# A change to a kernel

A Trainium2 kernel in raw Bass. Each change is traced through the code before it is run; then its result is given, and at the end why.

## The inputs

From the reference program:

~~~python
D_MODEL = 2048
BATCH = 1
SEQ = 256
DEPTH = 1
MIX_WIDTH = D_MODEL
DIFF_WIDTH = MIX_WIDTH // 2
SB_WIDTH = MIX_WIDTH - DIFF_WIDTH
DIFF_HEADS = 4
DIFF_QK_DIM = DIFF_WIDTH // (2 * DIFF_HEADS)
DIFF_V_DIM = 2 * DIFF_QK_DIM
SB_HEADS = 8
SB_HEAD_DIM = SB_WIDTH // SB_HEADS
D_FF = ((8 * D_MODEL // 3 + 255) // 256) * 256
ROPE_THETA = 500000.0
ROPE_DIM = DIFF_QK_DIM // 4
Q_BLOCK = 128
EPS = 1e-5
DIFF_QK_COLS = DIFF_HEADS * DIFF_QK_DIM
DIFF_V_COLS = DIFF_HEADS * DIFF_V_DIM
IN_COLS = 4 * DIFF_QK_COLS + DIFF_V_COLS + 3 * SB_WIDTH
kernel_name = "hybrid_diffattn_stickbreaking_macaron"
_drawn_inputs = setup_inputs
def setup_inputs(seed: int = 0) -> dict:
    key = jax.random.key(seed)
    ks = jax.random.split(key, 24)
    f32 = jnp.float32
    nrm = lambda k, shape, s: jax.random.normal(k, shape, f32) * s
    gain = lambda k, n: 1.0 + 0.01 * jax.random.normal(k, (DEPTH, n), f32)
    return {
        "x": jax.random.normal(ks[0], (BATCH, SEQ, D_MODEL), f32),
        "ffn1_norm": gain(ks[1], D_MODEL),
        "ffn1_w_gate": nrm(ks[2], (DEPTH, D_MODEL, D_FF), D_MODEL ** -0.5),
        "ffn1_w_up": nrm(ks[3], (DEPTH, D_MODEL, D_FF), D_MODEL ** -0.5),
        "ffn1_w_down": nrm(ks[4], (DEPTH, D_FF, D_MODEL), D_FF ** -0.5),
        "mix_norm": gain(ks[5], D_MODEL),
        "w_in": nrm(ks[6], (DEPTH, D_MODEL, IN_COLS), D_MODEL ** -0.5),
        "q_norm": gain(ks[7], DIFF_QK_DIM),
        "k_norm": gain(ks[8], DIFF_QK_DIM),
        "lambda_q1": nrm(ks[9], (DEPTH, DIFF_QK_DIM), 0.1),
        "lambda_k1": nrm(ks[10], (DEPTH, DIFF_QK_DIM), 0.1),
        "lambda_q2": nrm(ks[11], (DEPTH, DIFF_QK_DIM), 0.1),
        "lambda_k2": nrm(ks[12], (DEPTH, DIFF_QK_DIM), 0.1),
        "subln": gain(ks[13], DIFF_V_DIM),
        "w_out": nrm(ks[14], (DEPTH, MIX_WIDTH, D_MODEL), MIX_WIDTH ** -0.5),
        "ffn2_norm": gain(ks[15], D_MODEL),
        "ffn2_w_gate": nrm(ks[16], (DEPTH, D_MODEL, D_FF), D_MODEL ** -0.5),
        "ffn2_w_up": nrm(ks[17], (DEPTH, D_MODEL, D_FF), D_MODEL ** -0.5),
        "ffn2_w_down": nrm(ks[18], (DEPTH, D_FF, D_MODEL), D_FF ** -0.5),
        "final_norm": gain(ks[19], D_MODEL),
    }
def setup_inputs(seed=0):
    import zlib
    import numpy as np
    out = dict(_drawn_inputs(seed))
    spreads = {}
    factors = {'ffn1_norm': 8.0,
     'mix_norm': 5.838,
     'q_norm': 23.653,
     'k_norm': 23.969,
     'lambda_q1': 3.513,
     'subln': 64.0,
     'ffn2_norm': 44.51,
     'final_norm': 33.894,
     'lambda_q2': 6.841,
     'lambda_k2': 3.734}
    for name, (base, spread) in spreads.items():
        noise = np.random.default_rng([zlib.crc32(name.encode()), seed]).standard_normal(out[name].shape)
        drawn = base * np.exp(spread * noise) if base else spread * noise
        out[name] = __import__('jax').numpy.asarray(drawn.astype(out[name].dtype))
    for name, factor in factors.items():
        out[name] = (out[name] * factor).astype(out[name].dtype)
    return out
~~~

## The kernel

This version passes the check below. Parts that the changes do not touch are left out, as marked.

~~~python
from contextlib import ExitStack
import concourse.bass as bass
from concourse import mybir
F32 = mybir.dt.float32
F32R = mybir.dt.float32r
ALU = mybir.AluOpType
ACT = mybir.ActivationFunctionType
AX_X = mybir.AxisListType.X
P = 128
STRIP = 256
EPS = 1e-5
LAMBDA_INIT = 0.2
# ... lines 13 to 21 left out
def columns(table):
    at, out = 0, {}
    for name, n in table.items():
        out[name] = (at, at + n)
        at += n
    return out, at
def hybrid_layer(nc, x_t, params, consts, ffn1_gate, ffn1_up, ffn1_down, w_in, w_out,
# ... lines 29 to 31 left out
    T = x_t.shape[2]
    KB = D // P
    NS = D // STRIP
# ... lines 35 to 40 left out
    at = 0
    for n in (8, 8, FF // STRIP - 16):
        ff_parts.append((at, n))
        at += n
    def plan_ffn(gate, up, down, norm_in, norm_out):
        nonlocal s, g, r, part_at, moved_at
        for part, (f0, n) in enumerate(ff_parts):
            phases.append({"kind": "ffn_in", "s0": s, "g0": g, "bodies": n // 2, "kn": HALF_K, "f0": f0 // 2,
# ... lines 49 to 55 left out
            if last and norm_out == NORM_FINAL:
                phases.append({"kind": "residual", "bodies": NS // 2, "kn": n, **common})
                s, r = s + NS, r + NS
            else:
                common["last_moved"] = moved_at
                turns = last or (part == 1 and norm_out == NORM_FINAL)
                phases.append({"kind": "wide", "kn": HALF_K, "chunks": n // 2, "first": part == 0, "turns": turns,
# ... lines 63 to 67 left out
    phases.append({"kind": "mix", "s0": s, "bodies": 12, "kn": HALF_K})
    s += 24
    phases.append({"kind": "wide", "kn": HALF_K, "chunks": 4, "first": True, "turns": True, "moved": moved_at,
# ... lines 71 to 73 left out
    for n, ph in enumerate(phases):
        ph["after"] = phases[n - 1] if n else None
        ph["next_kn"] = phases[n + 1]["kn"] if n + 1 < len(phases) else None
    mix_s0 = next(ph["s0"] for ph in phases if ph["kind"] == "mix")
# ... lines 78 to 80 left out
    for p in range(2):
        for t in range(4):
            mix_strips.append(("diff_qk", 4 * p + t, (t * QK) // STRIP + p))
        for h in range(2):
            mix_strips.append(("diff_v", 2 * p + h, (4 * QK) // STRIP + 2 * p + h))
# ... lines 86 to 88 left out
    for kind, p in (("q", 0), ("k", 0), ("v", 0), ("q", 1), ("k", 1), ("v", 1),
                    ("q", 2), ("k", 2), ("q", 3), ("k", 3), ("v", 2), ("v", 3)):
        mix_strips.append(sb(kind, p))
    pe_steps = [(3, "norm", NORM_MIX), (4, "norm_spread", NORM_MIX)]
# ... lines 93 to 107 stand in the diff
    qk_bank = lambda n: 5 if n % 2 == 0 else 4
    banks_of = lambda step: str(qk_bank(step[1])) if step[0] == "qk_turn" else bank_sets[step[0]]
    order = [("norm", 0), ("rope", 0), ("x_turn", 0)] + [e[1:] for e in pe_steps]
    order += [("x_turn", 1), ("norm", NORM_FFN2), ("norm", NORM_FINAL), ("norm_spread", NORM_FINAL)]
    before = {}
    for n, step in enumerate(order):
        before[step] = {next(e for e in reversed(order[:n]) if b in banks_of(e))
                        for b in banks_of(step) if any(b in banks_of(e) for e in order[:n])}
    with ExitStack() as ctx:
        def sbuf(name, shape, dt=F32):
            return ctx.enter_context(nc.sbuf_tensor(name, [P, *shape], dt))
        def sem(name):
            return ctx.enter_context(nc.semaphore(name))
# ... lines 121 to 141 left out
        rest_gain = sbuf("rest_gain", [2])
        eps_mean = sbuf("eps_mean", [2, 2])
        subln_gain = sbuf("subln_gain", [2])
# ... lines 145 to 149 left out
        qk = sbuf("qk", [4, 2, T])
# ... lines 151 to 155 left out
        normed = sbuf("normed", [2, 2, T])
        silu_out = normed[:, :, :, :].rearrange("p t a n -> p t (a n)")
        h_blocks = h_split[:, :, :, :, :].rearrange("p (i s) k h t -> p i (s k) h t", s=2)
# ... lines 159 to 165 stand in the diff
        sum_weights = sbuf("sum_weights", [2, P], F32R)
        soft_split = sbuf("soft_split", [2, 2, 384], F32R)
        head_sq = sbuf("head_sq", [2, 4])
# ... lines 169 to 182 left out
        delta = [qk[:, 2 * i:2 * i + 2, :, :].rearrange("p h b n -> p h (b n)") for i in range(2)] + \
                [v[:, :, :, :].rearrange("p b h n -> p b (h n)"), flat(prob[:, 0:3, :], 0)]
        first_squares = [qk[:, st, :, :] for st in range(4)] + [head_out[:, h, :, :] for h in range(2)] + \
                        [squares[:, h, :, :] for h in range(2)]
        psum = ctx.enter_context(nc.psum_tensor("psum", [P, 8, 512], F32))
# ... lines 188 to 250 left out
        qk_normed = sem("qk_normed")
        qk_turned = sem("qk_turned")
        qk_ready = sem("qk_ready")
# ... lines 254 to 259 left out
        turned = sem("turned")
        turn_copied = sem("turn_copied")
        values_done = sem("values_done")
        out_squared = sem("out_squared")
# ... lines 264 to 269 stand in the diff
        diff_ready = sem("diff_ready")
        sb_scores_done = sem("sb_scores_done")
        sb_abs = sem("sb_abs")
        sb_z = sem("sb_z")
# ... lines 274 to 296 left out
        bank_freed = {
            "lambda": lambda n: (lam_exped, 1), "norm": lambda n: (norm_mean, n + 1),
            "norm_spread": lambda n: (norm_ready, 1), "rope": lambda n: (rope_ready, 1), "x_turn": lambda n: (res_done, 4 * n + 4), "qk_turn": lambda n: (qk_ready, n + 1),
            "scores": lambda n: (scored, n + 1),
            "turn": lambda n: (turn_copied, n + 1), "values": lambda n: (out_normed, n + 1),
# ... lines 302 to 337 left out
        def _(sp):
            moves = {}
            for ph in phases:
                source = weights_of(ph)
                def group_chunk(i, j):
                    c = 2 * ph["s0"] + 8 * i + j
                    sp.wait_ge(lo_made, 2 * c + 2 + 2 * (isinstance(c, int) and c == 6))
                    dst = w_raw[:, j % 4, :].rearrange("p (k n) -> p k n", n=2 * STRIP)
                    side_by_side = ph is phases[0] and isinstance(i, int) and i == 0
                    sp.dma_start(dst, source(i, j // 2 + 4 * (j % 2) if side_by_side else j)).then_inc(landed[j % 4], 16)
                def move_turned(count, quarters=4):
                    sp.wait_ge(hidden_32, count)
                    for q in range(quarters):
# ... lines 351 to 361 stand in the diff
                        group_chunk(i, j)
                        at_first = isinstance(i, int) and i == 0
                        if j == 5 and not at_first:
                            move_turned(ph["moved"] + i)
# ... lines 366 to 368 left out
                def wide_chunks(i):
                    for q in range(ph["chunks"]):
                        c = 2 * ph["s0"] + ph["chunks"] * i + q
                        sp.wait_ge(lo_made, 2 * c + 2)
                        dst = w_raw[:, c % 4, :].rearrange("p (k n) -> p k n", n=2 * STRIP)
                        sp.dma_start(dst, source(i, q)).then_inc(landed[c % 4], 16)
                        for count in moves.pop(c, ()):
                            move_turned(count, 3 if ph["g0"] is not None and ph["all_moved"] and count == ph["last_moved"] else 4)
                    if ph["turns"] and (i < 3 or ph["norm"] is None):
                        moves.setdefault(2 * ph["s0"] + ph["chunks"] * (i + 1) + 4, []).append(ph["moved"] + i + 1)
                def four_chunks(i):
                    for j in range(4):
                        c = 2 * ph["s0"] + 4 * i + j
                        sp.wait_ge(lo_made, 2 * c + 2)
                        if ph["kind"] == "mix" and 2 * i < WIDE:
                            dst = w_raw[:, j, :].rearrange("p (k s n) -> p k s n", s=2, n=STRIP)
                            for h, done in enumerate((wide_landed[j], landed[j])):
                                sp.dma_start(dst[:, :, h, :], source(i, j)(h)).then_inc(done, 16)
                            for count in moves.pop(c, ()):
                                move_turned(count)
# ... lines 389 to 394 stand in the diff
                    for i in range(ph["bodies"]):
                        four_chunks(i)
                elif ph is phases[0]:
                    for k in range(4):
                        sp.dma_start(x_res[:, k // 2, k % 2, :], x_t[:, k, :]).then_inc((x_landed if k % 2 else x_block_landed)[k // 2], 16)
                        for w in range(2):
                            dst = w_raw[:, w, :].rearrange("p (k n) -> p k n", n=2 * STRIP)
                            sp.dma_start(dst[:, k:k + 1, :], source(0, 4 * w)[:, k:k + 1, :]).then_inc(
                                landed[w] if k == 3 else piece_landed[2 * k + w], 16)
                    for j in range(2, 8, 2):
                        for st in range(j, j + 2):
                            sp.dma_start(x_res[:, st, :, :], x_t[:, 2 * st:2 * st + 2, :]).then_inc(x_landed[st], 16)
                        if j == 2:
                            dst = w_raw[:, 2, :].rearrange("p (k n) -> p k n", n=2 * STRIP)
                            for h, done in enumerate((half_landed, landed[2])):
                                sp.dma_start(dst[:, 2 * h:2 * h + 2, :], source(0, 1)[:, 2 * h:2 * h + 2, :]).then_inc(done, 16)
# ... lines 411 to 413 left out
                        if j == 2:
                            sp.dma_start(const_sb[:, 0:FIRST_CONSTS], consts[:, 0:FIRST_CONSTS]).then_inc(norm_consts_landed, 16)
                    sp.dma_start(const_sb[:, FIRST_CONSTS:], consts[:, FIRST_CONSTS:]).then_inc(consts_landed, 16)
                    with sp.Fori(1, ph["bodies"]) as i:
                        group_chunks(i)
                elif ph["kind"] == "ffn_in":
                    loop(sp, ph["bodies"], group_chunks, first=True)
# ... lines 421 to 425 left out
                elif ph["kind"] == "residual":
                    loop(sp, ph["bodies"], four_chunks)
            for n, (lo, hi) in enumerate(OUT_PARTS):
                if n % 2 == 0:
                    sp.wait_ge(out_ready, n + 1)
                    sp.dma_start(out_t[:, lo:hi, :], x_blocks[:, lo:hi, :]).then_inc(out_written, 16)
            sp.wait_ge(out_written, 16 * (len(OUT_PARTS) + 1))
# ... lines 433 to 462 left out
        def _(act):
            act.dma_start(param_sb[:, :], params).then_inc(params_landed, 16)
            nc.scalar.activation(warm[:, 1:2], nc.const_aps.tensor(1.0, (P, 1)), ACT.Copy)
            def hi_part(c, slot, kn, h):
                half = kn * STRIP // 2
                nc.scalar.activation(w_split[:, slot % 2, 0, h * half:(h + 1) * half],
                                     w_raw[:, slot, h * half:(h + 1) * half], ACT.Copy).then_inc(hi_made, 1)
            def hi_parts(c, turn, slot, kn):
                act.wait_ge(landed[slot], 16 * (turn + 1))
# ... lines 472 to 477 left out
            def copy_lo(s, j, factor):
# ... lines 479 to 481 left out
                nc.scalar.activation(lo_sum[:, j, :, :], psum[:, bank:bank + 2, 256:512], ACT.Copy,
                                     scale=factor).then_inc(lo_copied, 1)
            def x_hi_parts(strip, n):
                for b in range(2):
                    ins = nc.scalar.activation(x_split[:, strip, b, 0, :], x_res[:, strip, b, :], ACT.Copy,
                                               scale=gain_by_strip[:, n, strip, b:b + 1])
                ins.then_inc(x_hi_made, 1)
            def square_and_hi(q, strip, j, n, out=squares):
# ... lines 490 to 494 left out
                if n == NORM_FINAL:
                    act.wait_ge(squared, squared_value(q))
                    for b in range(2):
                        ins = nc.scalar.activation(x_res[:, strip, b, :], x_res[:, strip, b, :], ACT.Copy,
                                                   scale=gain_by_strip[:, n, strip, b:b + 1])
# ... lines 500 to 505 left out
            for k in range(4):
                st, b = k // 2, k % 2
                act.wait_ge((x_landed if b else x_block_landed)[st], 16)
                nc.scalar.activation(x_split[:, st, b, 0, :], x_res[:, st, b, :], ACT.Copy,
                                     scale=gain_by_strip[:, 0, st, b:b + 1]).then_inc(x_hi_made if b else entry_x_hi, 1)
                for w in range(2):
                    act.wait_ge(landed[w] if k == 3 else piece_landed[2 * k + w], 16)
                    cols = slice(2 * STRIP * k, 2 * STRIP * (k + 1))
                    nc.scalar.activation(w_split[:, w, 0, cols], w_raw[:, w, cols], ACT.Copy).then_inc(
# ... lines 515 to 532 left out
            def turned_high(part, i):
                act.wait_ge(hidden_turned, part + 1)
                nc.scalar.activation(h_blocks[:, i, :, 0, :], psum[:, 6:8, :].rearrange("p s (k t) -> p (s k) t", k=2),
                                     ACT.Copy).then_inc(hidden_hi, 1)
# ... lines 537 to 542 left out
            def ffn_in(ph):
                def body(i):
                    s = ph["s0"] + 4 * i
                    g = ph["g0"] + i
                    turn = ph["s0"] // 2 + 2 * i
# ... lines 548 to 550 left out
                    for j in range(8):
                        if zero and j in (2, 4):
                            first_x((j + 2, j + 3))
                        if not (zero and j < 2):
                            hi_parts(2 * s + j + 2, turn + (j + 2) // 4, (j + 2) % 4, ph["next_kn"] if at_end and j >= 6 else ph["kn"])
# ... lines 556 to 561 left out
                        if j == (6 if zero else 3):
# ... lines 563 to 567 left out
                            for t in range(2):
                                ins = nc.scalar.activation(silu_out[:, t, :], psum[:, t, :], ACT.Silu, scale=rstd_tok[:, t:t + 1])
                            ins.then_inc(silu_done, 1)
                loop(act, ph["bodies"], body, first=True, last=ph["kn"] != ph["next_kn"])
            def group_norm(ph, i):
                act.wait_ge(res_done, ph["r0"] + i + 1)
                for j in range(2):
                    square_and_hi(8 * ph["norm"] + 2 * i + j, 2 * i + j, j, ph["norm"], normed if i == 3 else squares)
# ... lines 576 to 579 left out
            def group_squares(ph, i):
                n = ph["norm"]
                for j in range(2):
                    if i < 3:
                        act.wait_ge(squares_added, 8 * n + 2 * i + j + 2 * n)
                    nc.scalar.activation((normed if i == 3 else squares)[:, j, :, :], x_res[:, 2 * i + j, :, :],
                                         ACT.Square).then_inc(squared, 1)
            def move_last_quarter(count):
                act.wait_ge(hidden_32, count)
                for a in range(4):
                    act.dma_start(hidden_moved[96:128, a, :, :, :], turned_32[32 * a:32 * a + 32, 3, :, :, :]).then_inc(hidden_landed, 16)
# ... lines 591 to 607 left out
            def residual(ph):
                n = ph["norm"]
                def last_strip():
# ... lines 611 to 615 left out
                    for b in range(2):
                        ins = nc.scalar.activation(x_res[:, NS - 1, b, :], x_res[:, NS - 1, b, :], ACT.Copy,
                                                   scale=gain_by_strip[:, n, NS - 1, b:b + 1])
# ... lines 619 to 622 left out
                def body(i):
                    at_start = isinstance(i, int) and i == 0
                    at_end = isinstance(i, int) and i == ph["bodies"] - 1
                    for j in range(2):
                        s = ph["s0"] + 2 * i + j
                        turn = ph["s0"] // 2 + i + j
# ... lines 629 to 632 left out
                        if kn is not None:
                            hi_parts(2 * s + 2, turn, a, kn)
# ... lines 635 to 640 left out
                        if kn is not None:
                            hi_parts(2 * s + 3, turn, b, kn)
# ... lines 643 to 649 left out
            def sb_hi_parts(p):
                act.wait_ge(sb_values_done, p + 1)
                nc.scalar.activation(h_split[:, 4 + p, :, 0, :], psum[:, 4:6, 0:256], ACT.Copy).then_inc(sb_hi, 1)
            def mix(ph):
                after = {cc: [] for cc in range(48)}
                def qk_square(n):
                    j = qk_strip[n] % 2
                    act.wait_ge(psum_freed, freed_value(ph["s0"] + (qk_strip[n] | 1)))
# ... lines 658 to 663 left out
                def evict_first(m):
# ... lines 665 to 668 left out
                    if mix_strips[m][0] == "diff_qk":
                        n = qk_strip.index(m)
                        if n:
                            act.wait_ge(qk_normed, n - 1)
                        ins = nc.scalar.activation(strip_sum[:, 0, :, :], psum[:, bank:bank + 2, 0:STRIP], ACT.Copy)
                    else:
                        act.wait_ge(norm_power, NORM_MIX + 1)
                        if m > 4:
                            act.wait_ge(values_done, 1)
# ... lines 678 to 685 stand in the diff
                def exps(p, maps):
                    if (p, maps[0]) == (0, 0):
                        act.wait_ge(lam_ones, 1)
                        nc.scalar.activation(lam_exp[:, :], psum[:, 4, 0:2], ACT.Exp).then_inc(lam_exped, 1)
                    act.wait_ge(max_step, 3 * p + 3)
                    for c in maps:
                        for b, (lo, hi) in enumerate(((0, 128), (128, 384))):
# ... lines 693 to 699 left out
                def scale_first_map(p):
                    act.wait_ge(exped, 2 * p + 2)
                    act.wait_ge(weight_step, 3 * p + 1)
                    for h in range(2):
                        for b, (lo, hi) in enumerate(((0, 128), (128, 384))):
                            ins = nc.scalar.activation(prob[:, h, lo:hi], prob[:, h, lo:hi], ACT.Copy,
                                                       scale=inv_sum[:, h, b:b + 1])
                    ins.then_inc(first_map_scaled, 1)
                def turn_copy(p):
                    act.wait_ge(turned, p + 1)
                    nc.scalar.activation(prob_t[:, :, :], psum[:, 4:6, 0:384], ACT.Copy).then_inc(turn_copied, 1)
# ... lines 711 to 716 left out
                    ins.then_inc(out_squared, 1)
                def out_hi_parts(p):
                    act.wait_ge(out_landed, 256 * (p + 1))
# ... lines 720 to 726 stand in the diff
                    act.wait_ge(sb_scores_done, p + 1)
                    act.wait_ge(out_squared, 2)
                    got = psum[:, 4:6, 0:384]
                    nc.scalar.activation(softplus, got, ACT.Abs, scale=SCALE).then_inc(sb_abs, 1)
                    nc.scalar.activation(z, got, ACT.Copy, scale=SCALE).then_inc(sb_z, 1)
                    act.wait_ge(sb_abs, p + 1)
                    nc.scalar.activation(softplus, softplus, ACT.Exp, scale=-1.0).then_inc(sb_log, 1)
                    act.wait_ge(sb_log, 2 * p + 1)
                    nc.scalar.activation(softplus, softplus, ACT.Ln, bias=1.0).then_inc(sb_log, 1)
                def sb_soft_high(p):
                    act.wait_ge(sb_soft, 2 * p + 2)
                    nc.scalar.activation(soft_split[:, 0, :, :], softplus, ACT.Copy).then_inc(sb_soft_hi, 1)
# ... lines 739 to 741 left out
                for cc, kind, n in pe_steps:
                    if kind == "scores":
                        after[cc + 2].append((exps_1, n))
                        after[cc + 3].append((exps_2, n))
                        after[cc + 4].append((scale_first_map, n))
                    if kind == "turn":
                        after[cc].append((turn_copy, n))
                    if kind == "qk_turn":
                        after[cc].append((qk_gain, n))
                    if kind == "values":
                        after[cc].append((out_square, n))
                    if kind == "sb_scores":
                        after[cc].append((sb_logs, n))
                        after[cc + 1].append((sb_soft_high, n))
                    if kind == "sb_sums":
# ... lines 757 to 762 stand in the diff
                    s = ph["s0"] + m
                    for half in range(2):
                        cc = 2 * m + half
# ... lines 766 to 768 left out
                        elif half:
                            if kind == "sb_qk":
                                copy_lo(s, m % 2, 1.0)
                            else:
# ... lines 773 to 775 left out
                                for b in range(2):
                                    ins = nc.scalar.activation(lo_sum[:, m % 2, b, :], psum[:, 2 * (m % 2) + b, 256:512],
                                                               ACT.Copy, scale=rstd_tok[:, b:b + 1])
# ... lines 779 to 787 left out
                        if cc % 4 == 3 and kind == "diff_qk":
                            qk_square(qk_strip.index(m - 1))
                            qk_square(qk_strip.index(m))
                        for task, p in after[cc]:
                            task(p)
            for ph in phases:
                {"ffn_in": ffn_in, "wide": wide, "residual": residual, "mix": mix}[ph["kind"]](ph)
            for n, (lo, hi) in enumerate(OUT_PARTS):
                if n == 0:
                    act.wait_ge(norm_spread_done, 3)
                    nc.scalar.activation(rstd[:, :], psum[:, 7, 0:T], ACT.Copy).then_inc(norm_ready, 1)
# ... lines 799 to 805 left out
        def _(dve):
            dve.sem_inc(lo_made, LO_CREDIT)
            dve.sem_inc(psum_freed, FREED_CREDIT)
            stt = nc.vector.scalar_tensor_tensor
# ... lines 810 to 823 left out
            def x_lo_parts(q, strip, n):
                dve.wait_ge(x_hi_made, q + 1)
                for b in range(2):
                    ins = stt(x_split[:, strip, b, 1, :], x_res[:, strip, b, :], gain_by_strip[:, n, strip, b:b + 1],
# ... lines 828 to 868 left out
            for k in range(4):
                st, b = k // 2, k % 2
                dve.wait_ge(x_hi_made if b else entry_x_hi, st + 1)
                stt(x_split[:, st, b, 1, :], x_res[:, st, b, :], gain_by_strip[:, 0, st, b:b + 1],
# ... lines 873 to 887 left out
            def prepare():
                dve.wait_ge(consts_landed, 16)
                for n, name in enumerate(("q_norm", "k_norm")):
# ... lines 891 to 894 left out
                    nc.vector.tensor_copy(rest_gain[:, n:n + 1], param(name)).then_inc(prepared, 1)
                dve.wait_ge(prepared, 2)
                nc.vector.memset(rest_gain[0:32, :], 1.0).then_inc(prepared, 1)
# ... lines 898 to 914 left out
            def moved_low(i, g):
                dve.wait_ge(hidden_hi, g + 1)
                for t in range(2):
                    high, low = (h_blocks[:, i, :, n, t * P:(t + 1) * P].rearrange("p b (a j) -> p b a j", a=4) for n in range(2))
# ... lines 919 to 975 left out
            def group_sums(ph, i):
                for j in range(2):
                    add_squares(8 * ph["norm"] + 2 * i + j, (normed if i == 3 else squares)[:, j, :, :], ph["norm"])
# ... lines 979 to 984 left out
            def x_from_moved(ph, i):
                dve.wait_ge(hidden_landed, 256 * (ph["moved"] + i + 1))
                for t in range(2):
                    blocks = x_blocks[:, 4 * i:4 * i + 4, t * P:(t + 1) * P].rearrange("p b (a j) -> p b a j", a=4)
                    ins = nc.vector.tensor_tensor(blocks, hidden_moved[:, :, :, t, :].rearrange("p a b j -> p b a j"), blocks, ALU.add)
                ins.then_inc(res_done, 1)
            def wide(ph):
                for i in range(4):
# ... lines 993 to 995 left out
                    for q in range(ph["chunks"]):
                        c = 2 * ph["s0"] + ph["chunks"] * i + q + 2
                        if q == ph["chunks"] - 1:
                            dve.wait_ge(chunk_used, used_value(c - 2))
                            for t in range(2):
# ... lines 1001 to 1005 left out
                                else:
                                    ins = stt(sums[:, t, :], got, ph["factor"], sums[:, t, :], ALU.mult, ALU.add)
# ... lines 1008 to 1018 left out
                        if q == ph["chunks"] - 1 and by_move:
                            if ph["g0"] is not None:
                                dve.wait_ge(psum_freed, ph["s0"] + FREED_CREDIT + sum(freed_steps(ph)[:i + 1]))
                            for t in range(2):
                                from_ = (psum[:, bank + t, :] if ph["g0"] is None else sums[:, t, :])
                                ins = nc.vector.transpose(turned_32[:, :, :, t, :].rearrange("p q b j -> p b q j"),
# ... lines 1025 to 1028 left out
                                dve.wait_ge(psum_freed, ph["s0"] + FREED_CREDIT + sum(freed_steps(ph)[:i + 1]))
# ... lines 1030 to 1036 left out
            def residual(ph):
                n = ph["norm"]
                def body(i):
                    at_start = isinstance(i, int) and i == 0
                    at_end = isinstance(i, int) and i == ph["bodies"] - 1
                    for j in range(2):
# ... lines 1043 to 1052 left out
                        if n == NORM_FINAL and at_end and j:
                            for block, done in enumerate(((last_block, 1), (chunk_used, used_value(2 * s + 1)))):
                                dve.wait_ge(*done)
                                stt(x_res[:, strip, block, :], psum[:, 2 * j + block, 0:256], ph["factor"], x_res[:, strip, block, :],
# ... lines 1057 to 1059 left out
                        stt(x_res[:, strip, :, :], psum[:, 2 * j:2 * j + 2, 0:256], ph["factor"], x_res[:, strip, :, :],
# ... lines 1061 to 1073 left out
            def mix(ph):
                after = {cc: [] for cc in range(50)}
                def by_head(j):
                    return strip_sum[:, j, :, :].rearrange("p b (h d) -> p b h d", h=2)
                def qk_rope(n):
                    j = qk_strip[n] % 2
                    u = by_head(j)
                    kind = (n % 4) // 2
                    table = lambda c, d0, d1: rope_tok[:, kind, c, :, d0:d1].unsqueeze(2).broadcast_to([P, 2, 2, d1 - d0])
                    dve.wait_ge(psum_freed, freed_value(ph["s0"] + (qk_strip[n] | 1)))
# ... lines 1084 to 1087 left out
                def qk_means(n):
                    dve.wait_ge(qk_squared, n + 1)
                    stt(head_mean[:, n % 2, :].rearrange("p (b h) -> p b h", b=2),
                        head_sq[:, n % 2, :].rearrange("p (b h) -> p b h", b=2), 1.0 / P, eps_mean[:, :, :],
                        ALU.mult, ALU.add).then_inc(qk_mean_done, 1)
                    j = qk_strip[n] % 2
                    dve.wait_ge(qk_products, n + 1)
                    nc.vector.tensor_tensor(by_head(j)[:, :, :, 0:32], turned_cos[:, n % 2, :, :, :], turned_sin[:, n % 2, :, :, :],
                                            ALU.add).then_inc(qk_roped, 1)
                def qk_normalize(n):
# ... lines 1098 to 1108 stand in the diff
                    stt(prob[:, :, :], psum[:, 4:8, 0:384], SCALE, mask, ALU.mult, ALU.add).then_inc(scored, 1)
                def maxima(p):
                    dve.wait_ge(scored, p + 1)
                    nc.vector.tensor_reduce(seg_max[:, :, :], prob[:, :, :].rearrange("p c (g n) -> p c g n", n=P), AX_X,
# ... lines 1113 to 1127 left out
                def weights(p):
                    dve.wait_ge(weight_step, 3 * p + 2)
                    dve.wait_ge(first_map_scaled, p + 1)
                    for h in range(2):
                        for b, (lo, hi) in enumerate(((0, 128), (128, 384))):
                            ins = stt(prob[:, h, lo:hi], prob[:, 2 + h, lo:hi], inv_sum[:, 2 + h, b:b + 1],
# ... lines 1134 to 1139 left out
                def out_normalize(p):
# ... lines 1141 to 1145 left out
                    for t in range(2):
                        ins = nc.vector.transpose(turned_32[:, :, :, t, :].rearrange("p q b j -> p b q j"),
                                                  out_tok[:, 512 * t:512 * (t + 1)].rearrange("p (b q j) -> p b q j", b=4, q=4))
                    ins.then_inc(out_32, 1)
                def out_lo_parts(p):
                    dve.wait_ge(out_hi, p + 1)
                    for h in range(2):
# ... lines 1153 to 1159 stand in the diff
                    return ap.rearrange("p h (g n) -> p h g n", n=P)[:, :, 0:3:2, :]
                def on_diagonals(name):
                    return const(name).unsqueeze(1).unsqueeze(1).broadcast_to([P, 2, 2, P])
                def sb_softplus(p):
                    dve.wait_ge(sb_log, 2 * p + 2)
                    stt(softplus, z, 0.0, softplus, ALU.max, ALU.add).then_inc(sb_soft, 1)
# ... lines 1166 to 1176 left out
                    nc.vector.tensor_tensor(diagonals(sb_weight), diagonals(sb_weight), on_diagonals("strict_neg"),
                                            ALU.add).then_inc(sb_expo, 1)
                early = {cc: [] for cc in range(50)}
                for cc, kind, n in pe_steps:
# ... lines 1181 to 1190 stand in the diff
                    if kind == "sb_scores":
                        after[cc].append((sb_softplus, n))
                        after[cc + 1].append((sb_soft_low, n))
                    if kind == "sb_sums":
                        after[cc].append((sb_exponent, n))
                    if kind == "sb_values" and cc < 48:
                        after[cc].append((sb_lo_parts, n))
                for cc, kind, n in pe_steps:
                    if kind == "scores":
                        after[cc].append((masked, n))
# ... lines 1201 to 1206 stand in the diff
                    nc.vector.tensor_tensor(qk[:, n % 2, :, :], strip_sum[:, j, :, :], both(rstd[:, :]),
                                            ALU.mult).then_inc(mix_scaled, 1)
                def evict_second(m):
# ... lines 1210 to 1223 left out
                for m, (kind, n, _) in enumerate(mix_strips):
                    s = ph["s0"] + m
                    j = m % 2
                    for half in range(2):
# ... lines 1228 to 1231 left out
                        elif half:
# ... lines 1233 to 1235 left out
                            else:
                                dve.wait_ge(lo_copied, copied_value(s))
                                for b in range(2):
                                    out = v[:, b, n % 2, :] if kind == "diff_v" else v[:, b, 0, :]
                                    ins = stt(out, psum[:, 2 * j + b, 0:256], rstd_tok[:, b:b + 1],
# ... lines 1241 to 1245 left out
                        for task, p in early[cc]:
# ... lines 1247 to 1262 left out
            for ph in phases:
                {"ffn_in": ffn_in, "wide": wide, "residual": residual, "mix": mix}[ph["kind"]](ph)
# ... lines 1265 to 1275 left out
        def _(pe):
# ... lines 1277 to 1298 left out
            def chunk(c, slot, j, kn, second, left, block_ready=None, still=False, turning=None):
                pe.wait_ge(lo_made, lo_value(c))
                w = w_split[:, slot % 2, :, 0:kn * STRIP].rearrange("p l (k n) -> p l k n", n=STRIP)
                for k in range(kn):
# ... lines 1303 to 1309 left out
                    def high(b):
# ... lines 1311 to 1313 left out
                    def low(b):
# ... lines 1315 to 1317 left out
                    if last:
                        low(0)
                        low(1)
                        high(0)
                        ins = high(1)
                    else:
                        high(0)
                        high(1)
                        low(0)
                        ins = low(1)
# ... lines 1328 to 1355 left out
            def turn_rope():
                pe.wait_ge(prepared, 3)
                wait_banks("rope", 0)
                for n in range(2):
                    for c in range(2):
                        for b in range(2):
                            at = 128 * n + 64 * c + 32 * b
# ... lines 1363 to 1365 left out
            def hidden_turn(g):
                pe.wait_ge(psum_freed, g[1])
                pe.wait_ge(hidden_ready, g[0])
                for k in range(4):
                    for b in range(2):
                        at = (k % 2) * T + b * P
                        ins = nc.tensor.transpose(psum[:, 6 + k // 2, at:at + P], hidden_tok[:, b, k * P:(k + 1) * P], const("ident"))
                ins.then_inc(hidden_turned, 1)
            def x_turn(n):
# ... lines 1375 to 1377 left out
                for k in range(4):
                    for b in range(2):
                        at = (k % 2) * T + b * P
                        ins = nc.tensor.transpose(psum[:, 6 + k // 2, at:at + P], source[:, b, k * P:(k + 1) * P], const("ident"))
# ... lines 1382 to 1497 left out
            def qk_turn(n):
                pe.wait_ge(qk_normed, n + 1)
                wait_banks("qk_turn", n)
# ... lines 1501 to 1507 stand in the diff
                pe.wait_ge(qk_ready, 4 * p + 4)
                wait_banks("scores", p)
                for c in range(4):
                    q, k = qk[:, c // 2, c % 2, :], qk[:, 2 + c // 2, c % 2, :]
# ... lines 1512 to 1514 left out
            def turn(p):
                pe.wait_ge(weight_step, 3 * p + 3)
                wait_banks("turn", p)
# ... lines 1518 to 1525 left out
            def values(p):
# ... lines 1527 to 1529 left out
                wait_banks("values", p)
# ... lines 1531 to 1535 left out
            def sb_scores(p):
                pe.wait_ge(mix_scaled, 2 * p + 2)
                wait_banks("sb_scores", p)
                for h in range(2):
                    q, k = qk[:, 0, h, :], qk[:, 1, h, :]
# ... lines 1541 to 1553 left out
            def sb_values(p):
                pe.wait_ge(sb_weights, p + 1)
                m = next(m for m, e in enumerate(mix_strips) if e[:2] == ("sb_v", 4 + p))
# ... lines 1557 to 1566 left out
            steps = {"lambda": lambda_sums, "norm": norm, "norm_spread": norm_spread, "qk_turn": qk_turn,
                     "scores": scores, "turn": turn, "values": values, "sb_scores": sb_scores, "sb_sums": sb_sums, "sb_values": sb_values}
            def mix(ph):
                for m, (kind, _, _) in enumerate(mix_strips):
                    s = ph["s0"] + m
                    for half in range(2):
# ... lines 1573 to 1583 left out
                        for cc, step, n in pe_steps:
                            if cc == 2 * m + half:
                                steps[step](n)
            for ph in phases:
                {"ffn_in": ffn_in, "wide": wide, "residual": residual, "mix": mix}[ph["kind"]](ph)
# ... lines 1589 to 1606 left out
    after = key[None, :] > key[:, None]
# ... lines 1608 to 1639 left out
~~~

## The check

Each version is built for the chip and then run in the instruction-level simulator with its race detector on. The run must end, and the outputs must be finite and agree with the reference within bounds. A version can fail by a data race, a semaphore race, a deadlock, NaN or inf, wrong values, a read of memory that it has not written, or a refusal by the build. The simulator fills memory that was never written with NaN and refuses most reads of bytes that still belong to an earlier tile.

## Change 1, to the kernel above

~~~diff
--- before.py
+++ after.py
@@ -93,15 +93,19 @@
     qk_strip = (0, 1, 2, 3, 6, 7, 8, 9)
     WIDE = 12
     for n, m in enumerate(qk_strip):
-        pe_steps.append((2 * (m | 1) + 3, "qk_turn", n))
-    pe_steps.append((11, "lambda", 0))
+        if n >= 4:
+            pe_steps.append((2 * (m | 1) + 3, "qk_turn", n))
+    pe_steps.append((13, "lambda", 0))
     for p in range(2):
-        pe_steps += [(12 * p + 10, "scores", p), (12 * p + 15, "turn", p), (12 * p + 16, "values", p)]
+        late = 2 * (p == 0)
+        pe_steps += [(12 * p + 10 + late, "scores", p), (12 * p + 15 + late + late // 2, "turn", p), (12 * p + 16 + late + late // 2, "values", p)]
     for p, (a, b, c) in enumerate(((29, 31, 33), (34, 36, 38), (40, 42, 46), (44, 46, 48))):
         pe_steps += [(a, "sb_scores", p), (b, "sb_sums", p), (c, "sb_values", p)]
     rank = {"values": 0, "sb_values": 0, "qk_turn": 0}
-    out_moves = {23: 0, 35: 1}
-    out_read_at = {22: 0, 37: 1}
+    qk_moves = {9: 0, 13: 1}
+    qk_read_at = {7: 0, 11: 1}
+    out_moves = {26: 0, 35: 1}
+    out_read_at = {26: 0, 37: 1}
     pe_steps.sort(key=lambda e: (e[0], rank.get(e[1], 1)))
     bank_sets = {"lambda": "4", "rope": "4", "x_turn": "67", "norm": "45", "norm_spread": "6", "scores": "4567", "turn": "45", "values": "67",
                  "sb_scores": "45", "sb_sums": "67", "sb_values": "45"}
@@ -159,7 +163,7 @@
         turned_32 = head_out[:, :, :, :].rearrange("p a b n -> p (a b n)").rearrange("p (q b t j) -> p q b t j", q=4, b=4, t=2)
         hidden_moved = lo_sum[:, :, :, :].rearrange("p a b n -> p (a b n)").rearrange("p (a b t j) -> p a b t j", a=4, b=4, t=2)
         out_tok = qk[:, 2:4, :, :].rearrange("p a b n -> p (a b n)")
-        out_moved = [hidden_moved, normed[:, :, :, :].rearrange("p a b n -> p (a b n)").rearrange("p (a b t j) -> p a b t j", a=4, b=4, t=2)]
+        out_moved = normed[:, :, :, :].rearrange("p a b n -> p (a b n)").rearrange("p (a b t j) -> p a b t j", a=4, b=4, t=2)
         hidden_tok = strip_sum[:, :, :, :].rearrange("p t a n -> p t (a n)")
         turned_cos = sbuf("turned_cos", [2, 2, 2, 32])
         turned_sin = sbuf("turned_sin", [2, 2, 2, 32])
@@ -264,6 +268,8 @@
         out_mean = sem("out_mean")
         out_power_done = sem("out_power_done")
         out_normed = sem("out_normed")
+        qk_32 = sem("qk_32")
+        qk_landed = sem("qk_landed")
         out_32 = sem("out_32")
         out_landed = sem("out_landed")
         out_hi = sem("out_hi")
@@ -351,11 +357,18 @@
                         for a in range(4):
                             sp.dma_start(hidden_moved[32 * q:32 * q + 32, a, :, :, :], turned_32[32 * a:32 * a + 32, q, :, :, :]).then_inc(
                                 hidden_landed, 16)
+                def move_qk(pair):
+                    sp.wait_ge(qk_32, pair + 1)
+                    for q in range(4):
+                        for a in range(4):
+                            sp.dma_start(hidden_moved[32 * q:32 * q + 32, a, :, :, :], turned_32[32 * a:32 * a + 32, q, :, :, :]).then_inc(
+                                qk_landed, 16)
                 def move_out(p):
                     sp.wait_ge(out_32, p + 1)
+                    sp.wait_ge(qk_turned, 4)
                     for q in range(4):
                         for a in range(4):
-                            sp.dma_start(out_moved[p][32 * q:32 * q + 32, a, :, :, :], turned_32[32 * a:32 * a + 32, q, :, :, :]).then_inc(
+                            sp.dma_start(out_moved[32 * q:32 * q + 32, a, :, :, :], turned_32[32 * a:32 * a + 32, q, :, :, :]).then_inc(
                                 out_landed, 16)
                 def group_chunks(i):
                     for j in range(8):
@@ -389,6 +402,8 @@
                         else:
                             dst = w_raw[:, j, 0:ph["kn"] * STRIP].rearrange("p (k n) -> p k n", n=STRIP)
                             sp.dma_start(dst, source(i, j)).then_inc(landed[j], 16)
+                        if ph["kind"] == "mix" and c - 2 * ph["s0"] in qk_moves:
+                            move_qk(qk_moves[c - 2 * ph["s0"]])
                         if ph["kind"] == "mix" and c - 2 * ph["s0"] in out_moves:
                             move_out(out_moves[c - 2 * ph["s0"]])
                 if ph["kind"] == "mix":
@@ -678,8 +693,17 @@
                         for b in range(2):
                             ins = nc.scalar.activation(v[:, b, 0, :], psum[:, bank + b, 0:STRIP], ACT.Copy, scale=rstd_tok[:, b:b + 1])
                     ins.then_inc(lo_copied, 2)
+                def moved_qk_gain(pair):
+                    act.wait_ge(qk_landed, 256 * (pair + 1))
+                    for n in (2 * pair, 2 * pair + 1):
+                        kind = n // 2
+                        for t in range(2):
+                            ins = nc.scalar.activation(qk[:, n, :, t * P:(t + 1) * P].rearrange("p h (a j) -> p h a j", a=4),
+                                                       hidden_moved[:, :, 2 * (n % 2):2 * (n % 2) + 2, t, :].rearrange("p a h j -> p h a j"),
+                                                       ACT.Copy, scale=rest_gain[:, kind:kind + 1])
+                        ins.then_inc(qk_ready, 1)
                 def qk_gain(n):
-                    act.wait_ge(qk_turned, n + 1)
+                    act.wait_ge(qk_turned, n - 3)
                     kind = (n % 4) // 2
                     nc.scalar.activation(qk[:, n % 4, :, :], psum[:, qk_bank(n), :].rearrange("p (h t) -> p h t", h=2),
                                          ACT.Copy, scale=rest_gain[:, kind:kind + 1]).then_inc(qk_ready, 1)
@@ -720,7 +744,7 @@
                     for d in range(2):
                         for t in range(2):
                             ins = nc.scalar.activation(h_split[:, 2 * p:2 * p + 2, d, 0, t * P:(t + 1) * P].rearrange("p h (a j) -> p h a j", a=4),
-                                                       out_moved[p][:, :, d:4:2, t, :].rearrange("p a h j -> p h a j"), ACT.Copy,
+                                                       out_moved[:, :, d:4:2, t, :].rearrange("p a h j -> p h a j"), ACT.Copy,
                                                        scale=subln_gain[:, d:d + 1])
                     ins.then_inc(out_hi, 1)
                 def sb_logs(p):
@@ -757,6 +781,8 @@
                         after[cc].append((sb_exp, n))
                     if kind == "sb_values" and cc < 48:
                         after[cc].append((sb_hi_parts, n))
+                for cc, pair in qk_read_at.items():
+                    after[cc].append((moved_qk_gain, pair))
                 for cc, p in out_read_at.items():
                     after[cc].append((out_hi_parts, p))
                 for m, (kind, n, _) in enumerate(mix_strips):
@@ -1098,11 +1124,17 @@
                     j = qk_strip[n] % 2
                     dve.wait_ge(qk_power_done, n + 1)
                     dve.wait_ge(qk_roped, n + 1)
-                    if n > 1:
-                        dve.wait_ge(qk_turned, n - 1)
-                    nc.vector.tensor_tensor(normed[:, n % 2, :, :].rearrange("p b (h d) -> p b h d", h=2), by_head(j),
+                    if n > 5:
+                        dve.wait_ge(qk_turned, n - 5)
+                    nc.vector.tensor_tensor(normed[:, :, n % 2, :].rearrange("p b (h d) -> p b h d", h=2), by_head(j),
                                             head_rstd[:, n % 2, :].rearrange("p (b h) -> p b h", b=2).unsqueeze(3).broadcast_to(
                                                 [P, 2, 2, P]), ALU.mult).then_inc(qk_normed, 1)
+                    if n in (1, 3):
+                        dve.wait_ge(qk_normed, n + 1)
+                        for t in range(2):
+                            ins = nc.vector.transpose(turned_32[:, :, :, t, :].rearrange("p q b j -> p b q j"),
+                                                      silu_out[:, t, :].rearrange("p (b q j) -> p b q j", b=4, q=4))
+                        ins.then_inc(qk_32, 1)
                 def masked(p):
                     dve.wait_ge(scores_done, p + 1)
                     mask = const("causal").unsqueeze(1).broadcast_to([P, 4, 384])
@@ -1153,7 +1185,7 @@
                         for d in range(2):
                             for t in range(2):
                                 high, low = (h_split[:, 2 * p + h, d, n, t * P:(t + 1) * P].rearrange("p (a j) -> p a j", a=4) for n in range(2))
-                                ins = stt(low, out_moved[p][:, :, 2 * h + d, t, :], subln_gain[:, d:d + 1], high.bitcast(F32),
+                                ins = stt(low, out_moved[:, :, 2 * h + d, t, :], subln_gain[:, d:d + 1], high.bitcast(F32),
                                           ALU.mult, ALU.subtract)
                     ins.then_inc(diff_ready, 1)
                 def diagonals(ap):
@@ -1181,10 +1213,6 @@
                     if kind == "norm":
                         early[cc].append((norm_means, n))
                         after[cc].append((norm_diagonal, n))
-                    if kind == "qk_turn":
-                        after[cc - 2].append((qk_rope, n))
-                        early[cc - 1].append((qk_means, n))
-                        after[cc - 1].append((qk_normalize, n))
                     if kind == "values":
                         early[cc + 1].append((out_means, n))
                         after[cc + 1].append((out_normalize, n))
@@ -1201,6 +1229,10 @@
                         after[cc + 1].append((maxima, n))
                         after[cc + 3].append((inverses, n))
                         after[cc + 4].append((weights, n))
+                for n, m in enumerate(qk_strip):
+                    after[2 * (m | 1) + 1].append((qk_rope, n))
+                    early[2 * (m | 1) + 2].append((qk_means, n))
+                    after[2 * (m | 1) + 2].append((qk_normalize, n))
                 for cc, p in out_read_at.items():
                     after[cc].append((out_lo_parts, p))
                 def mix_scale(n, j):
@@ -1501,7 +1533,7 @@
                 for h in range(2):
                     for b in range(2):
                         at = h * T + b * P
-                        ins = nc.tensor.transpose(psum[:, qk_bank(n), at:at + P], normed[:, n % 2, b, h * P:(h + 1) * P],
+                        ins = nc.tensor.transpose(psum[:, qk_bank(n), at:at + P], normed[:, b, n % 2, h * P:(h + 1) * P],
                                                   const("ident"))
                 ins.then_inc(qk_turned, 1)
             def scores(p):
~~~

### Trace

1. The hunks in order.
- Schedule: `qk_turn` on PE remains only for n=4..7 (cc 17, 17, 21, 21). `lambda` moves 11→13, `scores` 0 to 12, `turn` 0 to 18, `values` 0 to 19. `qk_moves`/`qk_read_at` are new, and `out_moves`/`out_read_at` for p=0 become 26/26.
- `out_moved` is now `normed` for both p. Semaphores `qk_32` and `qk_landed` are added.
- SP: `move_qk` (turned_32 → hidden_moved, which is lo_sum). `move_out` also waits for `qk_turned` 4.
- ACT: `moved_qk_gain`; `qk_gain` waits `n - 3`; `out_hi_parts` reads the single buffer.
- DVE: `normed[:, :, n % 2, :]`, wait `n - 5` for n>5, transposes at n=1 and 3. Task lists are built from `qk_strip` rather than `pe_steps`. `out_lo_parts` uses the single buffer.
- PE: the `qk_turn` operand is re-indexed.

2. Layout of the moved path. `silu_out[:, t, :]` is normed[t] flattened, so its column is 256*(n%2) + 128*h + d, and block b = 2*(n%2)+h, q = d//32. The 32x32 transpose puts feature j on partition 32a+j and token 32a+j' of half t in the free dimension. The DMA moves partitions 32a.. at q to 32q.. at a, so partition = d. `moved_qk_gain` reads blocks `2 * (n % 2):2 * (n % 2) + 2` and writes column t*128+32a+j of `qk[:, n, h]`. That is the q/k value `qk_gain` would have produced, with kind n//2 equal to the old (n%4)//2. Each AP has three free dimensions and SBUF operands, matching `out_hi_parts`. The PE read `normed[:, b, n % 2, ...]` matches the new write. Values agree.

3. Are normalize tasks still placed? For m|1 = 1, 3, 7, 9: rope at 3, 7, 15, 19, means at 4, 8, 16, 20, normalize likewise. The old cc-2, cc-1, cc-1 with cc=5, 9, 17, 21 gives the same numbers. Nothing printed loses a task.

4. Pair 0 into turned_32 (head_out). Could earlier DMAs still read it? The wide phase's last move (chunks=3, i=2) falls at mix chunk 1. DVE waits `hidden_landed` in `x_from_moved` before the mix norm, hence before after[4]. The same reads of hidden_moved precede `qk_32`, for which `move_qk` waits. DVE is strict FIFO, and the last transpose carries the increment. The transposes' read of normed has its own `dve.wait_ge(qk_normed, n + 1)`.

5. Pair 1 into turned_32 at DVE after[8]: have the pair-0 DMAs finished reading? `qk_normalize(3)` has no wait on `qk_landed`. ACT waits 256 in after[7], after its qk_square calls for n=2, 3, so `qk_squared` does not cover it. The cover is the weight pipeline: ACT makes hi of chunk 10 in cc 8, behind after[7], and DVE makes lo of chunk 10 in cc 8 before its after tasks, waiting on hi_made. The +2 distance is visible in `hi_parts(2 * s + j + 2, ...)` and in the wide `+ 2`; the mix lines themselves are left out. With that placement, qk_landed 256 precedes the second transposes.

6. The same chain orders hidden_moved: ACT's read in after[7] precedes hi(10), which precedes qk_32=2, which precedes the second `move_qk`. It also separates the two groups on qk_landed: 16 DMAs x 16 = 256, then 512, the second group issued only after the wait for 256.

7. Does another writer touch lo_sum between cc 4 and 11? The diff_v strips m=4, 5 would at first seem to, through `lo_sum[:, m % 2, b, :]`. That is corrected by `evict_first`, which writes v straight from `psum[..., 0:STRIP]` for the wide strips; with WIDE=12 the lo_sum branch starts at m=12, cc 25. The old `hidden_moved` for out 0 was live around cc 17..22, which fits. ACT's moved reads at after[11] are covered for the cc 25 write by the weight pipeline: later hi parts raise `hi_made`, DVE and PE wait in turn, and ACT waits on `chunk_used` before that write.

8. Scratch of `qk_square` is not printed. Could it be head_out or lo_sum? The before version kept turned_32 live from after[17] to 22 across `qk_square(6)` and (7) at cc 19, and the lo_sum move could also run there. A clash would have raced already.

9. SP progress. Chunk 9 waits for lo of chunk 5, and move_qk(0) for DVE after[4], which needs chunks up to 6. ACT after[7] needs chunk 9 for hi(9), already issued. Chunk 13 waits for lo 9; move_qk(1) needs DVE after[8], requiring chunk 10. ACT after[11] has chunk 13. Move_out(0) follows chunk 26 and needs DVE after[20] and PE cc 21; ACT after[26] needs no later chunk than 28, and the SP stall ends well before. No cycle appears.

10. Normed reuse. n=4, 5 overwrite data read only by DVE transposes. n=6 waits qk_turned 1 (turn of 4), n=7 waits 2 (turn of 5). `move_out` waits qk_turned 4, after PE's last read. Move_out(1) at chunk 35 waits lo 31, made at DVE cc 29 behind `out_lo_parts(0)` at 26, and that task waits out_hi. So both readers are finished.

11. turned_32 for out: `out_normalize(0)` at 20 follows scores 0, which needed qk_ready 4 and hence qk_landed 512. `out_normalize(1)` at 29 follows out_lo_parts(0) and out_landed 256.

12. out_tok is qk[:, 2:4]. `out_normalize(0)` and `qk_normalize(6)` share after[20]; the values loop appends first, so the transposes precede the increment that leads to qk_turned 3 and `qk_gain(6)`. Early[20] likewise keeps out_means before qk_means(6), the old relative order.

13. Counts and banks. qk_ready: 4 from the moved path, then 5..8; `(qk_ready, n + 1)` still fits. qk_gain(4) waits qk_turned 1, qk_gain(7) waits 4. Order: scores 0 (4567) waits for norm, norm_spread and x_turn; lambda waits scored 1 (DVE 12); exps at 14 read it; qk 5 in bank 4 waits lam_exped; turn 0 at 18 waits qk_ready 5 and 6 (ACT 17); qk 6, 7 wait turn_copied 1; scores 1 waits out_normed 1 (DVE 20) and qk_ready 8. Each is reached.

14. DVE after[15] runs inverses then rope; ACT runs qk_square before exps_2. After[16] runs weights, needing ACT after[16], which needs DVE after[15]. No loop. v is protected by `values_done` 1 for m=10, evicted near cc 23, past values 0 at 19.

15. Whoever raises `qk_power_done` and `qk_products` is left out; were it driven by "qk_turn" entries, n=0..3 would starve. No printed line shows that. rest_gain reaches ACT through DVE, qk_32, SP and qk_landed.

16. Weighing: no certain fault. The riskiest new access is the second transpose into turned_32 against the first move's reads, closed by `act.wait_ge(qk_landed, 256 * (pair + 1))` ahead of the hi part of chunk 10. The forecast is a pass, with the unprinted placement of the mix hi/lo parts as the main doubt.

Verdict before the run: it passes the check (chance of passing: 77 in 100).

### Result

The version passed the check. It also gave the right result on a Trainium2 chip.

## Why change 1 passed

A near version failed with a data race:

~~~text
RaceCondition: Single-core race (core 0)
WRITE(normed) without proper synchronization with prior op WRITE(normed) which is DVE instruction #555, but this WRITE is only synchronized with DVE instructions through #554. The current op is SDMA packets on HWDGE queue of SP (qSPDynamicHW) engines 0,1,2,3,4,5,6,7,8,9,10,11,12,13,14,15 (#434 on engine 0).
Prior Instruction I-4645 : DVE TensorTensor wait:S[qk_turned]>=1 out=[dt.float32@normed_set:[[1024, 128], [512, 2], [1, 256]]] in=[dt.float32@strip_sum_set:[[1024, 128], [1, 512]], dt.float32@head_rstd_set:[[8, 128], [1, 4], [0, 128]]] op=AluOpType.mult  update:S[qk_normed]++1
[cut]
~~~

From that version to this one:

~~~diff
--- before.py
+++ after.py
@@ -366,4 +366,5 @@
                 def move_out(p):
                     sp.wait_ge(out_32, p + 1)
+                    sp.wait_ge(qk_turned, 4)
                     for q in range(4):
                         for a in range(4):
~~~

With `out_moved` now being `normed` for both passes, `move_out(0)` sends DMA writes into a buffer that DVE and PE also use for the q/k strips n=4 to 7, and n=6 and n=7 are still to be written there when `out_32` reaches 1.

In DVE's `after[20]` list, the `values` loop puts `out_normalize(0)` first. The `qk_strip` loop later appends `qk_normalize(6)` and `qk_normalize(7)`. `out_32` therefore reaches 1 before those two write `normed`.

The near version waited only with `sp.wait_ge(out_32, p + 1)`. Its message shows this: the DMA write was ordered with DVE through #554, while #555 is a TensorTensor with `wait:S[qk_turned]>=1`. By `dve.wait_ge(qk_turned, n - 5)`, that is n=6.

The line that differs, `sp.wait_ge(qk_turned, 4)`, closes it. Only n=4 to 7 raise `qk_turned`, so 4 means that the transposes of n=7 are complete. That turn waited `pe.wait_ge(qk_normed, n + 1)`, which is 8, so every DVE write is done, and so is every PE read.

The rule comes from the message: a DMA write must be synchronized with the prior writer of the same bytes. The Trainium skill's page "Trainium Architecture — The Big Picture" says that the engines synchronize only through semaphores, and its page "DMA: Bandwidth & Descriptors" says that any semaphore wait for a DMA happens on the issuing sequencer.

The trace in hindsight. The forecast was right. Step 10 decided it: "`move_out` waits qk_turned 4, after PE's last read". It names the right line but speaks only of PE's reads. The DVE writes of n=6 and n=7, which the near version raced with, follow from the same wait and were not stated. Step 12 had the order in `after[20]` that the message confirms as #554 then #555. Step 16 ranked a different access as the riskiest.



Steps 5, 7, 8, 9, 14 and 15 lean on left-out lines or a guess: the placement of hi and lo parts, eviction times, the scratch of `qk_square`, and who raises `qk_power_done` and `qk_products`. The pass shows that no fault came of them in the simulator, though it does not prove each guess, and the separate chip run gave the right result.

To carry over. When a DMA destination is moved onto a buffer that another job still uses, check that the issuing engine waits for that job's last write and read. The semaphore that says the DMA's source is ready may be raised before them.
